# A change to a kernel

A Trainium2 kernel in raw Bass. Each change is traced through the code before it is run; then its result is given, and at the end why.

## The inputs

From the reference program:

~~~python
D_MODEL = 1024
BATCH = 1
SEQ = 256
DEPTH = 2
D_MIX = D_MODEL
D_FF = 2816
NSA_HEADS = 8
NSA_KV_GROUPS = 2
NSA_HEAD_DIM = 64
NSA_GROUP_SIZE = NSA_HEADS // NSA_KV_GROUPS
NSA_OUT = NSA_HEADS * NSA_HEAD_DIM
NSA_KV_DIM = NSA_KV_GROUPS * NSA_HEAD_DIM
CMP_BLOCK = 32
CMP_STRIDE = 16
SLC_BLOCK = 64
SLC_TOPK = 8
WINDOW = 512
Q_BLOCK = 128
POOL_WINDOWS = (2, 4, 8, 16)
POOL_GROUPS = 4
POOL_GROUP_DIM = 64
POOL_DIM = POOL_GROUPS * POOL_GROUP_DIM
GLA_HEADS = 4
GLA_KEY_DIM = 32
GLA_VAL_DIM = 64
GLA_GATE_RANK = 16
GLA_TAU = 16.0
GLA_CHUNK = 64
GLA_QK = GLA_HEADS * GLA_KEY_DIM
GLA_OUT = GLA_HEADS * GLA_VAL_DIM
IN_SPLITS = (NSA_OUT, NSA_KV_DIM, NSA_KV_DIM, NSA_KV_DIM, NSA_KV_DIM, NSA_KV_DIM, NSA_KV_DIM,
             3 * NSA_HEADS, POOL_DIM, GLA_QK, GLA_QK, GLA_OUT, GLA_GATE_RANK, GLA_OUT)
D_IN = NSA_OUT + 6 * NSA_KV_DIM + 3 * NSA_HEADS + POOL_DIM + 2 * GLA_QK + 2 * GLA_OUT + GLA_GATE_RANK
ALPHA = (2.0 * DEPTH) ** 0.25
LN_EPS = 1e-5
def setup_inputs(seed=0):
    out = dict(first_inputs(seed))
    for name, value in second_inputs(seed + 1).items():
        if name != "x":
            out[name + "_2"] = value
    return out
def setup_inputs(seed=0):
    import zlib
    import numpy as np
    out = dict(_drawn_inputs(seed))
    spreads = {}
    factors = {'cmp_pe': 3.684,
     'gla_ba': 3.363,
     'gla_norm_g': 3.501,
     'ada_b_2': 2.834,
     'ln_mix_b_2': 3.331,
     'ln_ffn_g_2': 8.388,
     'ln_ffn_b_2': 9.415,
     'mlstm_conv_b_2': 4.379,
     'mlstm_norm_w_2': 35.122,
     'mlstm_skip_2': 42.294,
     's5_lambda_re_2': 64.0,
     's5_lambda_im_2': 54.36,
     's5_b_re_2': 47.824,
     's5_b_im_2': 63.448,
     's5_c_re_2': 63.232,
     's5_c_im_2': 49.792,
     's5_log_dt_2': 40.752,
     's5_b_glu_2': 23.86,
     'ln_mix_g_2': 3.007}
    for name, (base, spread) in spreads.items():
        noise = np.random.default_rng([zlib.crc32(name.encode()), seed]).standard_normal(out[name].shape)
        drawn = base * np.exp(spread * noise) if base else spread * noise
        out[name] = __import__('jax').numpy.asarray(drawn.astype(out[name].dtype))
    for name, factor in factors.items():
        out[name] = (out[name] * factor).astype(out[name].dtype)
    return out
~~~

## The kernel

This version passes the check below. Parts that the changes do not touch are left out, as marked.

~~~python
from contextlib import ExitStack
import numpy as np
import concourse.bass as bass
from concourse import mybir
F32 = mybir.dt.float32
F32R = mybir.dt.float32r
U32 = mybir.dt.uint32
ALU = mybir.AluOpType
ACT = mybir.ActivationFunctionType
AX_X = mybir.AxisListType.X
P = 128
SEQ = 256
NT = SEQ // P
D = 1024
KD = D // P
DEPTH = 2
D_FF = 2816
CHUNK = 512
CHUNKS = [(c, min(CHUNK, D_FF - c)) for c in range(0, D_FF, CHUNK)]
NC = len(CHUNKS)
NG = NC * NT
# ... lines 22 to 34 left out
D_IN = sum(n for _, n in IN_SIZES)
# ... lines 36 to 48 left out
def shape_constants():
# ... lines 50 to 53 left out
    parts["ident"] = (p == f)
    parts["ones"] = np.ones((P, P))
# ... lines 56 to 90 left out
        self.sem, self.value = sem, 0
# ... lines 92 to 98 left out
        self.sem, self.names = sem, list(names)
# ... lines 100 to 106 left out
    def after(self, name, rep=0):
# ... lines 108 to 110 left out
        self.slot, self.landed, self.over, self.before = slot, landed, over, before
class Ring:
# ... lines 113 to 123 left out
        before, self.over[slot] = self.over[slot], [over, over]
        return Panel(slot, self.landed[slot][0], over, [b for i, b in enumerate(before) if b is not None and b not in before[:i]])
    def take_place(self, place, over):
        slot, at = divmod(place, 2)
        self.landed[slot][at] += 16
        before, self.over[slot][at] = self.over[slot][at], over
# ... lines 130 to 132 left out
        self.place, self.landed, self.before = place, landed, before
TAIL = SLOTS
UP_HALVES = 4 * NC - 2
MOD_LATE = {UP_HALVES - 1: NC - 2, UP_HALVES + 3: NC - 1}
# ... lines 137 to 140 left out
GATE_END = {(4 * c + 1 if c < NC - 1 else UP_HALVES - 2): c for c in range(NC)}
UP_END = {(4 * c + 3 if c < NC - 1 else UP_HALVES - 1): c for c in range(NC)}
# ... lines 143 to 146 left out
def build_program(nc, A, out, const_at, upto=None):
# ... lines 148 to 150 left out
def program(nc, A, out, const_at, stages, ctx):
    def sb(name, shape, dt=F32):
        return ctx.enter_context(nc.sbuf_tensor(name, shape, dt))
    def sem(name):
        return ctx.enter_context(nc.semaphore(name))
    psum = ctx.enter_context(nc.psum_tensor("psum", [P, 8, 512], F32))
    n_const = sum(n for _, n in const_at.values())
    consts = sb("consts", [P, n_const])
    def const(name):
        start, n = const_at[name]
        return consts[:, start:start + n]
    ident, ones = const("ident"), const("ones")
    x = sb("x", [P, NT, D])
    lnp = sb("lnp", [P, 3, D])
    bn = sb("bn", [P, NT, 2, 6])
    mv = sb("mv", [P, NT, 2])
    std = sb("std", [P, NT])
    rstd = sb("rstd", [P, NT])
    table_of = sb("table_of", [P, 1])
    eps = sb("eps", [P, 5])
    cols_a = sb("cols_a", [P, 120])
    cols_b = sb("cols_b", [P, 110])
    lam = sb("lam", [P, 96])
    pe_col = sb("pe_col", [P, DEPTH * 2, CMP_BLOCK])
    cond = sb("cond", [P, KD])
    w2bd = sb("w2bd", [P, DEPTH * 2, P])
    poolbd = sb("poolbd", [P, DEPTH * 2, P])
    gla_wa2 = sb("gla_wa2", [16, DEPTH, P])
    gla_norm = sb("gla_norm", [P, DEPTH, GLA_H * GLA_V])
# ... lines 180 to 189 stand in the diff
    y_dram = nc.dram_tensor("y_rows", [(EXPERTS - 1) * P, D], F32, kind="Internal").ap()
    rows_clear = sb("rows_clear", [P, 1])
    row_of_token = sb("row_of_token", [P, 2, NT], U32)
    ARENA = 18480
    places = (("ring", [P, SLOTS, SLOT]), ("tail", [P, HALF]), ("xT", [P, KD, SEQ]), ("z", [P, NT, D]), ("arena", [P, ARENA]))
    with ExitStack() as named:
        ring, tail, xT, z, arena = (named.enter_context(nc.sbuf_tensor(n, shape, F32)) for n, shape in places)
    ring_r, tail_r, xT_r, z_r, arena_r = (sb(n + "_r", shape, F32R) for n, shape in places)
# ... lines 198 to 211 left out
    cols_b_nat = cv.take(P)
    lam_nat = cv.take(P, parts=96)
    dt_nat = cv.take(2, parts=96)
    pe_nat = cv.take(DEPTH * 2, 2, HD, parts=CMP_BLOCK)
    ring_landed = [sem(f"ring_landed{i}") for i in range(SLOTS + 1)]
# ... lines 217 to 223 stand in the diff
    param_ready = sem("param_ready")
    dve_step, act_step, pool_step = sem("dve_step"), sem("act_step"), sem("pool_step")
    lnp_landed = sem("lnp_landed")
    first_tile_done = sem("first_tile_done")
    columns_done, x_columns = sem("columns_done"), sem("x_columns")
# ... lines 229 to 231 left out
    var_ready, std_ready = sem("var_ready"), sem("std_ready")
    x_ready = sem("x_ready")
    x_turned, xT_ready = sem("x_turned"), sem("xT_ready")
    upper_ready, lower_ready, halves_used = sem("upper_ready"), sem("lower_ready"), sem("halves_used")
    xh_ready, xl_ready = sem("xh_ready"), sem("xl_ready")
# ... lines 237 to 244 stand in the diff
    chosen, ranked, over_ready = sem("chosen"), sem("ranked"), sem("over_ready")
    x_stored, indexed, index_ready, rows_landed = sem("x_stored"), sem("indexed"), sem("index_ready"), sem("rows_landed")
    pick_ready, gathered, xg_ready = sem("pick_ready"), sem("gathered"), sem("xg_ready")
    xu_ready, xgh_ready = sem("xu_ready"), sem("xgh_ready")
    spread_ready, spread_turned, spread_copied = sem("spread_ready"), sem("spread_turned"), sem("spread_copied")
# ... lines 250 to 295 left out
    def s5_pe_order():
        names = []
        for n in range(S5_UNITS + 1):
            k, odd = divmod(n, 2)
# ... lines 300 to 323 left out
    def s5_dve_order():
        names = ["k_zero"]
        for n in range(S5_UNITS):
            k, odd = divmod(n, 2)
# ... lines 328 to 336 left out
    s5A = Events(sem("s5_act"), ["dt", "mag", "abs", "cos", "mag2", "phase0", "abs0", "rot0"] + [f"bt{i}" for i in range(4)] + s5_act_order() +
                 ["ones", "bias", "up0", "up1", "up2", "gelu1", "xh1", "up3", "sig00", "sig01"] +
# ... lines 339 to 390 left out
    def landed_half(pn, e=None):
        slot, at = divmod(pn.place, 2)
        n = pn.landed if e is None else e * STRIDE["landed"][slot][at] + pn.landed
        return (ring_landed, half_landed)[at][slot], n
    def place(pn, of=None):
        slot, at = divmod(pn.place, 2)
# ... lines 397 to 402 left out
        for dst, src in pieces:
            sp.dma_start(dst, src).then_inc(ring_landed[pn.slot], 16)
    def load_half(sp, pn, src, e=None):
# ... lines 406 to 412 left out
    cols_b_at = dict(ada_b=0, c=96, pool_scale=104, gla_ba=108)
# ... lines 414 to 416 left out
    def start_sp(sp):
        sp.dma_start(ident, A["consts"][:, 0:P]).then_inc(consts_landed, 16)
        sp.dma_start(x[:, :, :], A["x"].rearrange("b (t p) d -> p (b t) d", p=P)).then_inc(x_landed, 16)
    def start_act(act):
        def load(dst, src):
            load_param(act, params_landed, NPARAM, dst, src)
        load(cols_b_nat[0:96, :], A["ada_b_2"].rearrange("l (r p) -> (l r) p", p=P))
        load(cols_b_nat[96:104, :], A["c_2"].rearrange("b (r p) -> (b r) p", p=P))
        load(cols_b_nat[104:108, :], A["pool_scale"].rearrange("l (r p) -> (l r) p", p=P))
        load(cols_b_nat[108:110, :], A["gla_ba"])
        load(cols_a_nat[0:64, :], A["mlstm_conv_w_2"].rearrange("l k (r p) -> (l k r) p", p=P))
        load(cols_a_nat[64:80, :], A["mlstm_conv_b_2"].rearrange("l (r p) -> (l r) p", p=P))
        load(cols_a_nat[80:96, :], A["mlstm_norm_w_2"].rearrange("l (r p) -> (l r) p", p=P))
        load(cols_a_nat[96:112, :], A["mlstm_skip_2"].rearrange("l (r p) -> (l r) p", p=P))
        load(cols_a_nat[112:120, :], A["s5_d_2"].rearrange("l (r p) -> (l r) p", p=P))
        load(lam_nat[0:32, :], A["s5_lambda_re_2"].rearrange("l (s g) p -> (l s) (g p)", g=2))
        load(lam_nat[32:64, :], A["s5_lambda_im_2"].rearrange("l (s g) p -> (l s) (g p)", g=2))
    def columns_sp(sp):
        def load(dst, src):
            load_param(sp, params_landed, NPARAM, dst, src)
        load(dt_nat[64:96, :], A["s5_log_dt_2"].rearrange("l (s g) -> (l s) g", g=2))
        for i in range(2):
            load(pe_nat[:, :, i, :], A["cmp_pe"].rearrange("l v j d -> j (l v) d"))
    def mix_params_sp(sp):
# ... lines 441 to 451 stand in the diff
            load(poolbd[half, :, half], A["pool_w"].rearrange("l (t h) i o -> h i (l t) o", h=2)[i])
        load(gla_wa2[:, :, :], A["gla_wa2"].rearrange("l r n -> r l n"))
        for l in range(DEPTH):
            load(gla_norm[:, l, :], A["gla_norm_g"][l].partition_broadcast(P))
    def second_params_sp(sp):
        def load(dst, src):
            load_param(sp, second_params_landed, NSECOND, dst, src)
        for i, name in enumerate(("mlstm_wq_2", "mlstm_wk_2", "mlstm_wv_2")):
            load(qkv_w[:, i, :, :], A[name][0].rearrange("(t n) i o -> (n i) t o", n=P // QKV_BLOCK))
        load(gate_w[:, :, :], rows(A["mlstm_w_gates_2"][0]))
        load(gate_b[:, :], A["mlstm_b_gates_2"][0].partition_broadcast(P))
        load(router[:, :, :], rows(A["moe_router_2"][0]))
    def columns_act(act):
        act.wait_ge(param_cols, 4)
        act.copy(cols_a[:, :], psum[:, 0, 0:120]).then_inc(param_ready, 1)
        act.copy(cols_b[:, :], psum[:, 1, 0:110]).then_inc(param_ready, 1)
        act.copy(lam[:, :], psum[:, 2, 0:96]).then_inc(param_ready, 1)
        act.copy(pe_col[:, :, :], psum[:, 3, 0:4 * CMP_BLOCK].rearrange("p (v j) -> p v j", v=4)).then_inc(param_ready, 1)
        act.wait_ge(param_ready, 4)
        act.activation(cond[:, :], cols_b[:, 96:104], ACT.Silu).then_inc(param_ready, 1)
# ... lines 472 to 481 stand in the diff
        dve.memset(eps[:, 4:5], ROUND)
        dve.memset(eps[:, 2:3], RMS_EPS).then_inc(param_rows, 1)
    def columns_dve(dve):
        dve.wait_ge(params_landed, NPARAM[0])
        dve.tensor_copy(lam_nat[64:96, :].rearrange("s (g p) -> s g p", g=2),
                        dt_nat[64:96, :].unsqueeze(2).to_broadcast([32, 2, S5_P])).then_inc(param_rows, 1)
    def start_pe(pe):
        pe.wait_ge(consts_landed, 16)
        for _ in range(8):
            pe.matmul(psum[:, 4, 0:P], ident, ident, start=True, stop=True)
# ... lines 492 to 494 left out
    def columns_pe(pe):
        pe.wait_ge(params_landed, NPARAM[0])
        pe.wait_ge(param_rows, 2)
        pe.transpose(psum[:, 0, 0:120], cols_a_nat[0:120, :], ident[0:120, 0:120]).then_inc(param_cols, 1)
        pe.transpose(psum[:, 1, 0:110], cols_b_nat[0:110, :], ident[0:110, 0:110]).then_inc(param_cols, 1)
        pe.transpose(psum[:, 2, 0:96], lam_nat[:, :], ident[0:96, 0:96]).then_inc(param_cols, 1)
        for v in range(4):
            last = pe.transpose(psum[:, 3, v * CMP_BLOCK:(v + 1) * CMP_BLOCK],
                                pe_nat[:, v, :, :].rearrange("j a d -> j (a d)"), ident[0:CMP_BLOCK, 0:CMP_BLOCK])
        last.then_inc(param_cols, 1)
    def turn_x(pe, q, t):
# ... lines 506 to 508 left out
        for b in range(2):
# ... lines 510 to 513 left out
            for k in range(4):
                last = pe.transpose(psum[:, 2 * t + b, k * P:(k + 1) * P],
                                    x[:, t, (4 * b + k) * P:(4 * b + k + 1) * P], ident)
# ... lines 517 to 524 left out
    def modulate(eng, q, i):
        l, w = divmod(q - 6, 2)
        t, b = divmod(i, 2)
        eng.wait_ge(x_turned, 4 * q + i + 1)
        for k in range(4):
            dst, src = xT[:, 4 * b + k, t * P:(t + 1) * P], psum[:, i, k * P:(k + 1) * P]
            scale, shift = (mod_col[:, l, 3 * w + v, 4 * b + k:4 * b + k + 1] for v in (1, 0))
            if eng is nc.scalar:
                last = eng.activation(dst, src, ACT.Identity, scale=scale, bias=shift)
            else:
# ... lines 535 to 541 stand in the diff
        modulate(nc.vector, q, 3)
    def split_xT_dve(dve, q, t):
        for b in range(2):
            i = 2 * t + b
            part = slice(4 * b, 4 * b + 4), slice(t * P, (t + 1) * P)
            dve.wait_ge(xT_ready, 4 * q + i + 1)
# ... lines 548 to 553 left out
        part = slice(t * P, (t + 1) * P)
        dve.wait_ge(xh_ready, NT * n + t + 1)
        dve.tensor_tensor(xT_r[:, :, part], xT[:, :, part], xh[:, t, :, :], ALU.subtract).then_inc(xl_ready, 2)
    def keep_busy(pe, at, times):
        for _ in range(times):
            pe.matmul(psum[:, at, :], ones, const("bands")[:, 0:512], start=True, stop=True)
    def wait_xT(pe, q):
        pe.wait_ge(xT_ready, 4 * q + 4)
    def ln_pool(pool, m):
# ... lines 563 to 571 left out
        pool.dma_start(lnp[:, 0, :], g.partition_broadcast(P)).then_inc(lnp_landed, 16)
        pool.dma_start(lnp[:, 1, :], b.partition_broadcast(P)).then_inc(lnp_landed, 16)
        if m >= 6:
            pool.wait_ge(gate_stored, 16 * 8)
            pool.dma_start(lnp[:, 2, :], gate_dram[m - 6].partition_broadcast(P)).then_inc(lnp_landed, 16)
    def lnp_count(m):
        return 16 * (2 * (m + 1) + max(0, m - 5))
    def ln_dve(dve, step, m, source, ready, between=None, measured=None, own=None):
# ... lines 580 to 583 left out
        def residual(t):
# ... lines 585 to 588 left out
            if m >= 6:
                dve.tensor_tensor(z[:, t, :], y, lnp[:, 2, :], ALU.mult).then_inc(*step.one())
# ... lines 591 to 601 left out
        def center(t):
            dve.scalar_tensor_tensor(z[:, t, :], z[:, t, :], mv[:, t, 0:1], lnp[:, 0, :], ALU.subtract,
                                     ALU.mult).then_inc(*step.one())
        def scale(t):
# ... lines 606 to 609 left out
            dve.scalar_tensor_tensor(x[:, t, :], z[:, t, :], rstd[:, t:t + 1], lnp[:, 1, :], ALU.mult,
                                     ALU.add).then_inc(x_ready, 1)
        def measured_half(t, i):
            cols = slice(i * CHUNK, (i + 1) * CHUNK)
            y = source(t)[:, cols]
            if m >= 6:
                dve.tensor_tensor(z[:, t, cols], y, lnp[:, 2, cols], ALU.mult).then_inc(*step.one())
# ... lines 617 to 622 left out
        def scale_halves(t):
# ... lines 624 to 627 left out
            for i, signal in enumerate((x_columns, x_ready)):
                cols = slice(i * CHUNK, (i + 1) * CHUNK)
                dve.scalar_tensor_tensor(x[:, t, cols], z[:, t, cols], rstd[:, t:t + 1], lnp[:, 1, cols], ALU.mult,
# ... lines 631 to 658 left out
    def ln_act(act, m, t):
        half = m in (0, 2, 3, 5)
        if m == 0 and t == 0:
            act.wait_ge(param_rows, 1)
        act.wait_ge(var_ready, NT * m + t + 1)
        act.activation(std[:, t:t + 1], mv[:, t, 1:2], ACT.Sqrt,
                       bias=eps[:, 0:1] if half else eps[:, 1:2]).then_inc(std_ready, 1)
# ... lines 666 to 676 left out
    ada_acc = cv.take(CHUNK)
    ada_w = cv.take(2, KD, CHUNK // 2)
    ada_w_end = cv.at
    cv = Carve(ada_w_end - 2 * HALF)
    y_sum = cv.take(NT, D)
    y_end = cv.at
    late_gate = cv.take(NT, EXPERTS + 1)
# ... lines 684 to 690 stand in the diff
    hT_slots, hTl_slots = cv.take(FT, P), cv.take(FT, P)
    xg = cv.take(KD, P)
    xu = Carve(cv.at).take(KD, P)
    xgl = cv.take(KD, P)
    cv = Carve(cv.at)
# ... lines 696 to 704 left out
    class Pass:
        def __init__(self, key, tiles=NT, e=None):
# ... lines 707 to 711 left out
            self.first = key * NG if e is None else e * (NC * tiles) + 5 * NG
# ... lines 713 to 721 left out
        def banks(self, c, t):
            b = 2 * self.tiles * ((c + 1) % 2) + 2 * t
            return psum[:, b, :], psum[:, b + 1, :]
        def groups(self, c):
            return self.first + self.tiles * (c + 1)
        def before(self, g, lag=2):
            v = self.first + (g - lag + 1)
            return v if not isinstance(v, int) or v > 0 else None
    def half_of(i):
        if i < UP_HALVES:
            c, j = divmod(i, 4)
            return ("g", c, j) if j < (2 if c < NC - 1 else 1) else ("u", c, j - (2 if c < NC - 1 else 1))
        return "d", 2 * (i - UP_HALVES), 0
    def ffn_sp(sp, key, wg, wu, wd, e=None):
        for i in range(FFN_HALVES):
# ... lines 737 to 739 left out
            else:
                c0, w = CHUNKS[c]
                k = slice(j * KD // 2, (j + 1) * KD // 2) if c < NC - 1 else slice(0, KD)
# ... lines 743 to 745 left out
                columns_sp(sp)
            if (key, i) == (0, 5):
                mix_params_sp(sp)
            if (key, i) == (1, 5):
                second_params_sp(sp)
# ... lines 751 to 757 stand in the diff
            lhs, lhs_low = parts
            pe.matmul(dst, lhs_low, rhs, start=start, stop=False)
            pe.matmul(dst, lhs, rhs, start=False, stop=False)
            return pe.matmul(dst, lhs, rhs_low, start=False, stop=stop)
        def two(dst, parts, rhs, start):
# ... lines 763 to 765 left out
        def half_up(i):
# ... lines 767 to 769 left out
            k0, nk = (4 * j, 4) if c < NC - 1 else (0, KD)
# ... lines 771 to 774 left out
            if tiles == 1 and i < 2:
                dst = r.banks(c, 0)[0][:, 0:w]
# ... lines 777 to 787 left out
            for t in range(tiles):
                dst = r.banks(c, t)[0 if is_gate else 1][:, 0:w]
# ... lines 790 to 792 left out
            for t in range(tiles):
                dst = r.banks(c, t)[0 if is_gate else 1][:, 0:w]
# ... lines 795 to 797 left out
        def opening():
# ... lines 799 to 804 left out
            def products(i, t, x_part, w_parts, start=False, stop=False):
                dst = r.banks(0, t)[i // 2][:, 0:w]
# ... lines 807 to 913 left out
        def turn(c):
            for t in range(tiles):
                g = tiles * c + t
                pe.wait_ge(h_ready, r.first + (g + 1))
                for f in range(CHUNKS[c][1] // P):
# ... lines 919 to 938 stand in the diff
                c = i // 4
                if tiles == NT and e is not None and c == 0:
                    pe.wait_ge(moe_added, e + 1)
                if c >= 2:
# ... lines 943 to 948 stand in the diff
            if r.n == 0 and i == 0:
                pe.wait_ge(xl_ready, 4)
            if i == 4 and r.n == 0:
                pe.wait_ge(param_ready, 4)
            if r.n is not None and r.n > 0 and i < 3:
                if i == 0:
                    opening()
            elif r.n is not None and i >= FFN_HALVES - UPPERS:
                if i == FFN_HALVES - 1:
                    last_halves()
            else:
                (half_up if i < UP_HALVES else half_down)(i)
            if i in GATE_END and GATE_END[i] > 0 or i == UP_HALVES:
                c = GATE_END[i] - 1 if i in GATE_END else NC - 1
# ... lines 963 to 968 stand in the diff
                columns_pe(pe)
            if i == 4 * 2 + 3 and tiles == 1 and r.last:
                turn_spread(pe)
            if i == 4 * 3 + 1 and tiles == 1 and not r.last:
                index_pe(pe, e + 1)
# ... lines 974 to 977 left out
        if has_mod:
            pe.wait_ge(mod_ready, (r.n + 1) * NC)
    def upper_act(act, r, i):
        act.wait_ge(*landed_half(PN[r.key, i], r.e))
        before = PN[r.key, "upper"][i // 2].before if r.e is None and i < UPPERS else []
# ... lines 983 to 998 left out
    def ffn_act(act, r):
        tiles = r.tiles
        def silu(c):
            w = CHUNKS[c][1]
            for t in range(tiles):
# ... lines 1004 to 1009 left out
                act.activation(act_g[:, g % 2, 0:w], r.banks(c, t)[0][:, 0:w], ACT.Silu).then_inc(act_ready, 1)
        def copy_h(c):
            nf = CHUNKS[c][1] // P
            for t in range(tiles):
                act.wait_ge(h_turned, r.first + (tiles * c + t + 1))
                act.copy(r.hT[:, 4 * c:4 * c + nf, t * P:(t + 1) * P],
                         r.banks(c, t)[0][:, 0:nf * P].rearrange("p (f n) -> p f n", f=nf)).then_inc(hT_ready, 1)
        for i in range(FFN_HALVES):
# ... lines 1018 to 1030 left out
            if i == UP_HALVES + 1:
                copy_h(NC - 1)
# ... lines 1033 to 1050 left out
    def ffn_dve(dve, step, r):
        tiles = r.tiles
        def hidden(c):
# ... lines 1054 to 1056 left out
            for t in range(tiles):
# ... lines 1058 to 1062 left out
                dve.tensor_tensor(h[:, g % 2, 0:w], act_g[:, g % 2, 0:w], r.banks(c, t)[1][:, 0:w], ALU.mult)\
                   .then_inc(h_ready, 1)
        def lower_h(c):
            nf = CHUNKS[c][1] // P
            for t in range(tiles):
                part = slice(4 * c, 4 * c + nf), slice(t * P, (t + 1) * P)
                dve.wait_ge(hT_ready, r.first + (tiles * c + t + 1))
                dve.tensor_tensor(r.hTl[:, part[0], part[1]],
                                  r.banks(c, t)[0][:, 0:nf * P].rearrange("p (f n) -> p f n", f=nf),
                                  r.hT[:, part[0], part[1]], ALU.subtract).then_inc(hL_ready, 1)
        has_mod = r.n is not None and r.n < 4
        for i in range(FFN_HALVES):
            if i == UP_HALVES - 1 and r.e is None:
                lower_h(NC - 2)
# ... lines 1077 to 1084 left out
            elif r.e is not None:
                with dve.If(r.e < EXPERTS - 1):
                    lower_dve(dve, r.next(), i + 2 - FFN_HALVES)
            if i - 1 in GATE_END and GATE_END[i - 1] > 0 or i == UP_HALVES + 1:
                c = GATE_END[i - 1] - 1 if i - 1 in GATE_END else NC - 1
                if i != UP_HALVES - 1 or r.e is not None:
# ... lines 1091 to 1096 stand in the diff
                if has_mod and i in MOD_LATE:
                    mod_out(dve, r.n, MOD_LATE[i], mod_sums(r, MOD_LATE[i]))
                hidden(UP_END[i])
                if has_mod:
                    ada(dve, step, r.n, UP_END[i], 0)
                    ada(dve, step, r.n, UP_END[i], 1)
# ... lines 1103 to 1120 left out
    def ada(dve, step, n, c, j):
        i = n * NC + c
        if i == 0 and j == 0:
            dve.wait_ge(param_ready, 5)
        if i > 0 and j == 0:
            dve.wait_ge(mod_done, i)
        dve.wait_ge(ada_landed[j], 16 * (i + 1))
        sums = ada_acc[:, j * (CHUNK // 2):(j + 1) * (CHUNK // 2)]
        for k in range(KD):
            src = ada_w[:, j, k, :]
            if k == 0:
                ins = dve.tensor_scalar(sums, src, cond[:, k:k + 1], None, ALU.mult)
            else:
                ins = dve.scalar_tensor_tensor(sums, src, cond[:, k:k + 1], sums, ALU.mult, ALU.add)
            if k < KD - 1:
                ins.then_inc(*step.one())
                dve.wait_ge(*step.now())
# ... lines 1138 to 1157 stand in the diff
            if i > 0:
                pool.wait_ge(ada_ready, 2 * i - 1 + j)
            c0 = a * CHUNK + j * (CHUNK // 2)
            pool.dma_start(ada_w[:, j, :, :], rows(A["ada_w_2"][l])[:, :, c0:c0 + CHUNK // 2]).then_inc(ada_landed[j], 16)
    def gate_pool(pool, n):
        for c in range(NC):
            i = n * NC + c
            if c == 0:
                load_ada(pool, i)
            if c < NC - 1:
# ... lines 1168 to 1178 stand in the diff
    vv = cv.take(2, NT, P)
    gates = cv.take(NT, 3 * HEADS)
    zc = cv.take(2, 2, SEQ)
    g1 = cv.take(2, CMP_STRIDE)
    g1rep = cv.take(HEADS, CMP_STRIDE)
# ... lines 1184 to 1264 left out
    def mix_pe(pe, l, q):
# ... lines 1266 to 1294 left out
        def turn_p(i):
            t, b, r0, nr, nk, at = unit(i)
            pe.wait_ge(*mixV.after(f"p{i}", l))
            for g in range(GROUPS):
                for j in range(nr):
                    for kt in range(t + 1):
                        from_, to = g * CHUNK + j * nk + kt * P, kt * nr * P + j * P
                        mm = pe.transpose(bank(at + g)[:, to:to + P], p_sb[:, i % 2, from_:from_ + P], ident)
# ... lines 1303 to 1353 left out
        for t in range(NT):
            mm = pe.transpose(bank(5)[:, t * P:(t + 1) * P], gl_kd[:, t * P:(t + 1) * P], ident)
# ... lines 1356 to 1367 left out
        for n, dst in enumerate((half(5, 1), half(4, 0), half(5, 0))):
# ... lines 1369 to 1401 left out
        for v in range(2):
            for j in range(CMP_BLOCK):
                late, pos = divmod(j, CMP_STRIDE)
# ... lines 1405 to 1458 left out
        for t in range(NT):
            mm = pe.transpose(bank(2)[:, t * P:(t + 1) * P], pc[:, t, :, :].rearrange("p h n -> p (h n)"), ident)
        mm.then_inc(*mixP.inc("pcT", l))
        pe.wait_ge(*mixA.after("pcT", l))
        for t in range(NT):
            for j in range(2):
                mm = pe.transpose(bank(2)[:, (2 * t + j) * P:(2 * t + j + 1) * P], oC[:, t, j * P:(j + 1) * P], ident)
# ... lines 1466 to 1479 left out
    def mix_act(act, step, l):
# ... lines 1481 to 1487 left out
        act.activation(gl_abs, gl_abs, ACT.Ln, bias=1.0).then_inc(*mixA.inc("ln1", l))
# ... lines 1489 to 1513 left out
        act.activation(ss_std[:, :, :], ss[:, :, :], ACT.Sqrt, bias=eps[:, 2:3], scale=1.0 / GLA_V)\
           .then_inc(*mixA.inc("ss_std", l))
        def exps(i):
            t, b, r0, nr, nk, at = unit(i)
            act.wait_ge(*mixV.after(f"m{i}", l))
            for g in range(GROUPS):
                for j in range(nr):
                    u = g * nr + j
                    ins = act.activation(p_sb[:, i % 2, u * nk:(u + 1) * nk], bank(at + g)[:, j * nk:(j + 1) * nk], ACT.Exp,
                                         bias=nmax[:, i, u:u + 1], accum_out=rsum[:, i, u:u + 1])
# ... lines 1524 to 1556 left out
        for i in range(2):
            ins = act.mul(xh[:, :, 4 + i, :], bank(0)[:, i * SEQ:(i + 1) * SEQ].rearrange("p (t n) -> p t n", t=NT), cols_b[:, 104 + 2 * l + i:105 + 2 * l + i])
# ... lines 1559 to 1571 left out
    def mix_dve(dve, step, l):
# ... lines 1573 to 1579 left out
        dve.tensor_scalar(gl_min, bank(0)[:, SEQ:2 * SEQ], cols_b[:, 108 + l:109 + l], None, ALU.add)\
# ... lines 1581 to 1714 left out
        for i in range(2):
            ins = dve.scalar_tensor_tensor(xT_r[:, 4 + i, :].rearrange("p (t n) -> p t n", t=NT),
                                           bank(0)[:, i * SEQ:(i + 1) * SEQ].rearrange("p (t n) -> p t n", t=NT),
                                           cols_b[:, 104 + 2 * l + i:105 + 2 * l + i], xh[:, :, 4 + i, :], ALU.mult, ALU.subtract)
# ... lines 1719 to 1734 left out
    def mix_pool(pool, step, l):
# ... lines 1736 to 1739 left out
        pool.tensor_copy(ident_r, ident)
# ... lines 1741 to 1868 left out
    def mlstm_pe(pe):
# ... lines 1870 to 1932 left out
        for j in range(8):
            t, c4 = divmod(j, 4)
# ... lines 1935 to 1952 left out
        pe.matmul(bank(7)[:, f0 + ML_HEADS:f0 + 2 * ML_HEADS], ones, logf[:, 0, :], start=True, stop=False)
# ... lines 1954 to 1957 left out
        for j in range(NP2):
# ... lines 1959 to 1962 left out
            if j == 5:
                pe.wait_ge(*mlV.after("diag"))
                for t, to in enumerate((4, 7)):
                    mm = pe.matmul(bank(to), ones, diag[:, t, :, :].rearrange("p h n -> p (h n)"), start=True, stop=True)
# ... lines 1967 to 1977 left out
        for t in range(NT):
# ... lines 1979 to 1981 left out
            for i in range(ML_HEADS * (t + 1)):
                mm = pe.transpose(ml_turned(t)[:, i * P:(i + 1) * P], sd[t][:, i * P:(i + 1) * P], ident)
# ... lines 1984 to 1994 left out
        def turn_h(t, i):
            pe.wait_ge(*(mlV.after(f"hn{t}") if i < 2 else mlV.after(f"hs{t}{i - 2}")))
            for c in range(4):
                ct = 4 * i + c
                mm = pe.transpose(bank(4 * t + i % 2)[:, c * P:(c + 1) * P], hn[:, t, ct * P:(ct + 1) * P], ident)
# ... lines 2000 to 2002 left out
        def high_out(t, i):
            pe.wait_ge(*mlA.after(f"yh{t}{i}"))
            for k in range(4):
                j, at = divmod(k, 2)
# ... lines 2007 to 2014 left out
        def low_out(t, i):
# ... lines 2016 to 2019 left out
            for k, half in order:
                j, at = divmod(k, 2)
# ... lines 2022 to 2047 left out
    def mlstm_act(act, step):
# ... lines 2049 to 2055 left out
        for j in range(NP2):
# ... lines 2057 to 2061 left out
            for i in (2 * j, 2 * j + 1):
                ins = act.activation(xc[:, i, :], xc[:, i, :], ACT.Silu, bias=col_a("conv_b", i))
# ... lines 2064 to 2071 left out
        act.activation(logf[:, :, :], logf[:, :, :], ACT.Ln, bias=1.0).then_inc(*mlA.inc("ln1"))
# ... lines 2073 to 2076 left out
        for t in range(NT):
            nk = P * (t + 1)
            act.wait_ge(*mlV.after(f"m{t}"))
            for hh in range(ML_HEADS):
                ins = act.activation(sd[t][:, hh * nk:(hh + 1) * nk], sd[t][:, hh * nk:(hh + 1) * nk], ACT.Exp,
                                     bias=ml_neg[:, t, hh:hh + 1])
# ... lines 2083 to 2093 left out
        def deviation(t):
            act.wait_ge(*mlV.after(f"mv{t}"))
            act.activation(ml_std[:, t, :], ml_v2[:, t, :], ACT.Sqrt, bias=eps[:, 1:2]).then_inc(*mlA.inc(f"hstd{t}"))
# ... lines 2097 to 2109 left out
    def mlstm_dve(dve, step):
# ... lines 2111 to 2168 left out
        def copy_v(j):
            t, c4 = divmod(j, 4)
# ... lines 2171 to 2189 left out
        for t in range(NT):
            ins = dve.tensor_tensor(diag[:, t, :, :], ident.unsqueeze(1).to_broadcast([P, ML_HEADS, P]),
# ... lines 2192 to 2222 left out
        def moments(n):
            t, hh = divmod(n, ML_HEADS)
# ... lines 2225 to 2317 left out
        for i, part in enumerate(("re", "im")):
# ... lines 2319 to 2322 left out
    def s5_discrete_act(act):
# ... lines 2324 to 2329 left out
        act.activation(l_cos, l_cos, ACT.Sin, scale=-TURN, bias=eps[:, 3:4]).then_inc(*s5A.inc("cos"))
# ... lines 2331 to 2364 left out
    def s5_scale_b_dve(dve, step, piece):
# ... lines 2366 to 2369 left out
        later, part = divmod(piece, 2)
# ... lines 2371 to 2376 left out
        ins = dve.tensor_tensor(wide[:, part, :, :, :], b_t1.unsqueeze(2).to_broadcast([P, S5_T, 2, S5_H]), own, ALU.mult)
# ... lines 2378 to 2386 left out
    def s5_unit(n):
        k, u = divmod(n, 2)
# ... lines 2389 to 2395 left out
    def s5_sp(sp):
        sp.wait_ge(halves_used, 5 * FFN_HALVES)
        for i, part in enumerate(("re", "im")):
# ... lines 2399 to 2404 left out
        for i in range(4):
            h_, value = divmod(i, 2)
# ... lines 2407 to 2432 left out
    def s5_angles(act, k):
        if k > 0:
            act.wait_ge(*s5A.after(f"rot{k - 1}"))
        for j in range(QUAD):
            turns = turn[:, QUAD * k + j:QUAD * k + j + 1]
            act.activation(phase[:, j, :], steps, ACT.Identity, scale=turns)
            ins = act.activation((whole if k > 0 else whole_first)[:, j, :], steps, ACT.Identity, scale=turns, bias=eps[:, 4:5])
# ... lines 2440 to 2444 left out
    def s5_rotations(act, k):
# ... lines 2446 to 2453 left out
        act.activation(r[:, 0, :, :], r[:, 0, :, :], ACT.Sin, scale=-TURN, bias=eps[:, 3:4]).then_inc(*s5A.inc(f"rot{k}"))
    def s5_copy_b(act, i):
        act.wait_ge(*s5P.after(f"bt{i}"))
        half, which = divmod(i, 4)
        act.copy(BT[:, which // 2, which % 2, 4 * half:4 * half + 4, :], bank(turned_b(i)).rearrange("p (k n) -> p k n", n=P))\
           .then_inc(*s5A.inc(f"bt{i}"))
    def s5_act(act, step):
# ... lines 2461 to 2498 left out
        act.copy(glu_ones, ones[0:1, :]).then_inc(*s5A.inc("ones"))
        act.wait_ge(bias_landed, 16)
        act.copy(bias_hi, z_row[0:1, :]).then_inc(*s5A.inc("bias"))
# ... lines 2502 to 2516 left out
        part = slice(k1 - KD // 2, k1)
# ... lines 2518 to 2537 left out
    def s5_dve(dve, step):
# ... lines 2539 to 2586 left out
        dve.wait_ge(*s5A.after("bias"))
# ... lines 2588 to 2595 left out
    def gated_dve(dve, step, h_, t):
# ... lines 2597 to 2602 left out
        link(dve.tensor_tensor(gate, gate, lnp[:, 2, cols], ALU.mult))
# ... lines 2604 to 2618 left out
    def turn_b(pe, i):
        half, which = divmod(i, 4)
        for k in range(4):
            s0 = QUAD * (4 * half + k)
            mm = pe.transpose(bank(turned_b(i))[:, k * P:(k + 1) * P],
                              (b_wide, b_next)[which // 2][:, which % 2, s0:s0 + QUAD, :, :].rearrange("p s g h -> p (s g h)"),
                              ident)
# ... lines 2626 to 2629 left out
    def s5_pe(pe):
# ... lines 2631 to 2652 left out
        def turn_c(k):
# ... lines 2654 to 2658 left out
            for i in range(2):
                mm = pe.transpose(bank(7)[:, i * P:(i + 1) * P], c_nat[:, i, k, :], ident)
# ... lines 2661 to 2671 left out
        def inputs(n):
            k, u = divmod(n, 2)
# ... lines 2674 to 2687 left out
        for n in range(S5_UNITS + 1):
            k, odd = divmod(n, 2)
# ... lines 2690 to 2708 left out
        def biased(p, t):
            h_, is_value = divmod(p, 2)
# ... lines 2711 to 2753 left out
    def route_pe(pe, q):
# ... lines 2755 to 2767 left out
        pe.matmul(bank(6)[:, EXPERTS:2 * EXPERTS], ones, r_sel[:, 0, :], start=True, stop=False)
        pe.matmul(bank(6)[:, EXPERTS:2 * EXPERTS], const("upto"), r_sel[:, 1, :], start=False, stop=True)
        for t in range(NT):
            mm = pe.matmul(bank(6)[:, 2 * EXPERTS:3 * EXPERTS], ones, r_sel[:, t, :], start=t == 0, stop=t == NT - 1)
# ... lines 2772 to 2856 left out
    def turn_rows(pe, e):
        pe.wait_ge(rows_landed, 16 * e)
        for k in range(KD):
            mm = pe.transpose(bank(6 + k // 4)[:, (k % 4) * P:(k % 4 + 1) * P], x_rows[:, k * P:(k + 1) * P], ident)
# ... lines 2861 to 2870 left out
    def gathered_dve(dve, e, parts=(0, 1), ready=None):
        dve.wait_ge(*((gathered, e + 1) if ready is None else ready))
        for part in parts:
            for k in range(4 * part, 4 * part + 4):
                ins = dve.tensor_scalar(xu[:, k, :], bank(6 + k // 4)[:, (k % 4) * P:(k % 4 + 1) * P],
                                        mod_col[:, 1, 4, k:k + 1], mod_col[:, 1, 3, k:k + 1], ALU.mult, ALU.add)
            ins.then_inc(xu_ready, 1)
    def gathered_act(act, e, parts=(0, 1)):
        for part in parts:
# ... lines 2880 to 2882 left out
        for part in parts:
# ... lines 2884 to 2886 left out
    def turn_spread(pe):
        pe.wait_ge(spread_ready, 1)
        pe.wait_ge(xg_ready, 2 * EXPERTS)
        for t in range(NT):
            mm = pe.transpose(bank(6)[:, t * P:(t + 1) * P], spread[:, t, :], ident)
# ... lines 2892 to 2903 left out
        for i, dst in enumerate((z, y_sum)):
# ... lines 2905 to 2911 left out
    def summed_dve(dve, piece):
        t, which = divmod(piece, 3)
# ... lines 2914 to 2916 left out
        elif which == 1:
            dve.wait_ge(sums_ready, 3 * t + 1)
            ins = dve.tensor_tensor(z[:, t, :], z[:, t, :], lnp[:, 2, :], ALU.mult)
# ... lines 2920 to 2960 left out
    def last_dve(dve, step):
# ... lines 2962 to 2974 left out
        def center(t):
            dve.wait_ge(var_ready, NT * 9 + t + 1)
            dve.scalar_tensor_tensor(z[:, t, :], z[:, t, :], mv[:, t, 0:1], lnp[:, 0, :], ALU.subtract, ALU.mult)\
               .then_inc(*step.one())
        def scale(t):
            dve.wait_ge(std_ready, NT * 9 + t + 1)
            link(dve.reciprocal(rstd[:, t:t + 1], std[:, t:t + 1]))
            dve.scalar_tensor_tensor(x[:, t, :], z[:, t, :], rstd[:, t:t + 1], lnp[:, 1, :], ALU.mult, ALU.add)\
               .then_inc(x_ready, 1)
        for half in range(2):
            cols = slice(half * 512, (half + 1) * 512)
            dve.wait_ge(*((half_done, EXPERTS) if half == 0 else (halves_used, (5 + EXPERTS) * FFN_HALVES)))
            dve.tensor_tensor(y_scaled[:, cols], acc(0, half), lnp[:, 2, cols], ALU.mult).then_inc(last_scaled, 1)
# ... lines 2988 to 3082 left out
        for st, earlier, later in zip(stages, [""] + stages, stages[1:] + [""]):
# ... lines 3084 to 3163 left out
        for st, earlier, later in zip(stages, [""] + stages, stages[1:] + [""]):
# ... lines 3165 to 3232 left out
        for st, earlier, later in zip(stages, [""] + stages, stages[1:] + [""]):
# ... lines 3234 to 3275 left out
def prepare(nc, inputs, upto=None):
    const_at, consts = shape_constants()
    arrays = {"in_" + name: np.ascontiguousarray(inputs[name]) for name in INPUTS}
    arrays["in_consts"] = consts
    A = {name[3:]: nc.dram_tensor(name, a.shape, mybir.dt.from_np(a.dtype), kind="ExternalInput").ap()
         for name, a in arrays.items()}
# ... lines 3282 to 3291 left out
~~~

## The check

Each version is built for the chip and then run in the instruction-level simulator with its race detector on. The run must end, and the outputs must be finite and agree with the reference within bounds. A version can fail by a data race, a semaphore race, a deadlock, NaN or inf, wrong values, a read of memory that it has not written, or a refusal by the build. The simulator fills memory that was never written with NaN and refuses most reads of bytes that still belong to an earlier tile. The race detector takes semaphore waits and drains, with what follows from them, as order. Queue order serves between TensorE's matmuls and transposes, except in the row-tile case below; on another engine it does not order a compute instruction's write after an earlier compute instruction's read, whatever the distance. It also counts as data races, when nothing orders them, two engines on one PSUM bank and 32-partition quadrant, reads included; two matmuls from different row tiles of one tiling mode into one bank and quadrant; and two Pool instructions in which different Q7 cores both read or both write the same 16 partitions, the cores being counted from each operand's start partition. A wait on an engine's compute instruction covers its earlier compute instructions. Most reads of SBUF or PSUM bytes last written under another tensor's name are refused, padding included.

## Change 1, to the kernel above

~~~diff
--- before.py
+++ after.py
@@ -180,10 +180,11 @@
     qkv_w = sb("qkv_w", [P, 3, ML_T, QKV_BLOCK])
     gate_w = sb("gate_w", [P, 3 * ML_T, 2 * ML_HEADS])
     gate_b = sb("gate_b", [P, 2 * ML_HEADS])
-    one_row = sb("one_row", [P, 7])
     over = sb("over", [1, 1], mybir.dt.int32)
     router = sb("router", [P, KD, EXPERTS])
     mod_col = sb("mod_col", [P, DEPTH, 6, KD])
+    mod_row = sb("mod_row", [P, 2, P])
+    mod_nat = sb("mod_nat", [64 + 6 * KD, P])
     token_of_slot = sb("token_of_slot", [P, 1], U32)
     x_dram = nc.dram_tensor("x_rows", [SEQ, D], F32, kind="Internal").ap()
     gate_dram = nc.dram_tensor("gate_rows", [4, D], F32, kind="Internal").ap()
@@ -217,7 +218,7 @@
     half_landed = [sem(f"half_landed{i}") for i in range(SLOTS - 1)]
     ring_freed = [sem(f"ring_freed{i}") for i in range(SLOTS + 1)]
     x_landed, consts_landed, params_landed = sem("x_landed"), sem("consts_landed"), sem("params_landed")
-    params_clear, row_clear = sem("params_clear"), sem("row_clear")
+    params_clear = sem("params_clear")
     mix_params_landed, second_params_landed = sem("mix_params_landed"), sem("second_params_landed")
     param_rows = sem("param_rows")
     param_cols = sem("param_cols")
@@ -237,8 +238,8 @@
     act_ready, h_ready = sem("act_ready"), sem("h_ready")
     h_turned, hT_ready, hL_ready = sem("h_turned"), sem("hT_ready"), sem("hL_ready")
     ada_landed = [sem(f"ada_landed{j}") for j in range(2)]
-    ada_ready, mod_done, mod_ready, gate_row_ready, gate_stored = (
-        sem("ada_ready"), sem("mod_done"), sem("mod_ready"), sem("gate_row_ready"), sem("gate_stored"))
+    ada_ready, mod_done, mod_ready, gate_stored = sem("ada_ready"), sem("mod_done"), sem("mod_ready"), sem("gate_stored")
+    mod_landed, mod_turned, mod_cols = sem("mod_landed"), sem("mod_turned"), sem("mod_cols")
     b_landed, c_landed, bias_landed = sem("b_landed"), sem("c_landed"), sem("bias_landed")
     route_done, routed, route_exp = sem("route_done"), sem("routed"), sem("route_exp")
     first_gathered = sem("first_gathered")
@@ -441,11 +442,11 @@
         def load(dst, src):
             load_param(sp, mix_params_landed, NMIX, dst, src)
         ada_b = A["ada_b_2"].rearrange("l (v r f n) -> l v f r n", v=6, f=4, n=P)
+        load(consts[:, P:], A["consts"][:, P:])
+        sp.wait_ge(params_clear, 3)
         for l in range(DEPTH):
             for w in range(2):
-                load(gate_rows[:, 4 * l + 2 * w:4 * l + 2 * w + 2, :], ada_b[l, 2 + 3 * w])
-        load(consts[:, P:], A["consts"][:, P:])
-        sp.wait_ge(params_clear, 2)
+                load(gate_rows[0:P:32, 4 * l + 2 * w:4 * l + 2 * w + 2, :], ada_b[l, 2 + 3 * w])
         for i in range(2):
             half = slice(i * HD, (i + 1) * HD)
             load(w2bd[half, :, half], A["cmp_w2"].rearrange("l v i o -> i (l v) o"))
@@ -472,10 +473,8 @@
     def start_pool(pool):
         pool.memset(w2bd[:, :, :], 0.0).then_inc(params_clear, 1)
         pool.memset(poolbd[:, :, :], 0.0).then_inc(params_clear, 1)
+        pool.memset(lnp[:, 2, :], 0.0).then_inc(params_clear, 1)
     def start_dve(dve):
-        dve.memset(one_row[:, :], 0.0).then_inc(row_clear, 1)
-        dve.wait_ge(row_clear, 1)
-        dve.memset(one_row[:, 3:4], 1.0)
         dve.memset(eps[:, 0:1], 4.0 * LN_EPS)
         dve.memset(eps[:, 1:2], LN_EPS)
         dve.memset(eps[:, 3:4], np.pi / 2)
@@ -535,7 +534,7 @@
                 last = eng.tensor_scalar(dst, src, scale, shift, ALU.mult, ALU.add)
         last.then_inc(xT_ready, 1)
     def modulate_act(act, q, t):
-        act.wait_ge(mod_ready, 24)
+        act.wait_ge(mod_cols, (q - 6) // 2 + 1)
         for i in ((0, 1), (2,))[t]:
             modulate(nc.scalar, q, i)
     def modulate_dve(dve, q):
@@ -684,7 +683,7 @@
     expert_gate = late_gate[:, :, 1:]
     route = cv.take(NT, 128)
     y_low_at = cv.at
-    gate_rows = lnp[0:4, 2, :].rearrange("p (a n) -> p a n", a=8)
+    gate_rows = lnp[:, 2, :].rearrange("p (a n) -> p a n", a=8)
     xh = z_r[:, :, :].rearrange("p t (k n) -> p t k n", k=KD)
     upper = [ring_r[:, 3, 0:HALF], ring_r[:, 3, HALF:], tail_r[:, :]]
     cv = Carve(of=arena_r)
@@ -751,7 +750,14 @@
     def mod_sums(r, c):
         if c >= NC - 2:
             return r.banks(NC - 1, 1)[1][:, (c - NC + 4) * P:(c - NC + 5) * P]
-        return r.banks(c, 0)[1]
+        return r.banks(c, 0)[1][:, 0:P]
+    def is_gate_piece(i):
+        return i % 12 // 2 in (2, 5)
+    def column_pieces(i):
+        return sum(not is_gate_piece(j) for j in range(i))
+    MOD_LAYER = {2: 0, 4: 1}
+    def mod_columns(r):
+        return r.banks(1, 0)[1][:, 2 * P:2 * P + 6 * KD]
     def ffn_pe(pe, r):
         key, e, tiles = r.key, r.e, r.tiles
         def three(dst, parts, rhs, rhs_low, start, stop):
@@ -919,20 +925,17 @@
                     mm = pe.transpose(r.banks(c, t)[0][:, f * P:(f + 1) * P], h[:, g % 2, f * P:(f + 1) * P], ident)
                 mm.then_inc(h_turned, 1)
         def mod(c):
-            l, a = divmod(r.n * NC + c, 12)
-            v, part = divmod(a, 2)
             dst = mod_sums(r, c)
             pe.wait_ge(ada_ready, 2 * (r.n * NC + c + 1))
             pe.wait_ge(mix_params_landed, NMIX[0])
-            if v in (2, 5):
-                pe.wait_ge(param_rows, 1)
-                for f in range(4):
-                    mm = pe.matmul(dst[0:4, :], one_row[:, 3 - f:7 - f], ada_acc[:, f * P:(f + 1) * P], start=f == 0, stop=f == 3)
-                mm.then_inc(mod_done, 1)
-            else:
-                for f in range(4):
-                    mm = pe.matmul(dst[:, f:f + 1], ada_acc[:, f * P:(f + 1) * P], ones[:, 0:1], start=True, stop=True)
-                mm.then_inc(mod_done, 1)
+            for f in range(4):
+                mm = pe.matmul(dst[32 * f:32 * f + 32, :], ones[:, 0:32], ada_acc[:, f * P:(f + 1) * P], start=True, stop=True)
+            mm.then_inc(mod_done, 1)
+        def turn_mod():
+            l = MOD_LAYER[r.n]
+            pe.wait_ge(mod_landed, 16 * column_pieces(12 * (l + 1)))
+            pe.transpose(mod_columns(r), mod_nat[64 * l:64 * l + 48, :], ident[64 * l:64 * l + 48, 64 * l:64 * l + 48])\
+              .then_inc(mod_turned, 1)
         has_mod = r.n is not None and r.n < 4
         for i in range(FFN_HALVES):
             if i < UP_HALVES and i % 4 == 0:
@@ -943,6 +946,8 @@
                     pe.wait_ge(hL_ready, r.groups(c - 2))
                     if has_mod:
                         pe.wait_ge(mod_ready, r.n * NC + c - 1)
+                    if r.n in MOD_LAYER and c == 3:
+                        pe.wait_ge(mod_cols, MOD_LAYER[r.n] + 1)
             if i >= UP_HALVES:
                 c = (i - UP_HALVES) // 2
                 pe.wait_ge(hL_ready, r.groups(max(c, NC - 2)) if tiles == NT and c < NC - 1 else r.groups(c))
@@ -963,6 +968,8 @@
                 turn(c)
                 if has_mod and c < NC - 2:
                     mod(c)
+                if r.n in MOD_LAYER and c == 1:
+                    turn_mod()
             if has_mod and i in MOD_LATE:
                 mod(MOD_LATE[i])
             if i == 2 and r.n == 0:
@@ -1091,6 +1098,8 @@
                     lower_h(c)
                 if has_mod and c < NC - 2:
                     mod_out(dve, r.n, c, mod_sums(r, c))
+                if r.n in MOD_LAYER and c == 1:
+                    mod_columns_dve(dve, r)
             if has_mod and i - 1 in MOD_LATE and MOD_LATE[i - 1] == NC - 1:
                 mod_out(dve, r.n, NC - 1, mod_sums(r, NC - 1))
             if i in UP_END:
@@ -1138,20 +1147,28 @@
             else:
                 ins.then_inc(ada_ready, 1)
     def mod_out(dve, n, c, sums):
-        l, a = divmod(n * NC + c, 12)
+        i = n * NC + c
+        l, a = divmod(i, 12)
         v, part = divmod(a, 2)
-        i = n * NC + c
         dve.wait_ge(mod_done, i + 1)
-        if v in (2, 5):
+        if is_gate_piece(i):
             j = 2 * (2 * l + v // 3) + part
             if j == 0:
                 dve.wait_ge(mix_params_landed, NMIX[0])
-            dve.scalar_tensor_tensor(gate_rows[:, j, :], sums[0:4, :], 1.0, gate_rows[:, j, :], ALU.add, ALU.add)\
+            dve.scalar_tensor_tensor(gate_rows[:, j, :], sums, 1.0, gate_rows[:, j, :], ALU.add, ALU.add)\
                .then_inc(mod_ready, 1)
         else:
-            bias = cols_b[:, l * 48 + a * 4:l * 48 + a * 4 + 4]
-            dve.scalar_tensor_tensor(mod_col[:, l, v, part * 4:part * 4 + 4], sums[:, 0:4],
-                                     1.0 if v in (1, 4) else 0.0, bias, ALU.add, ALU.add).then_inc(mod_ready, 1)
+            k = column_pieces(i)
+            if k >= 2:
+                dve.wait_ge(mod_landed, 16 * (k - 1))
+            dve.tensor_copy(mod_row[:, k % 2, :], sums).then_inc(mod_ready, 1)
+    def mod_columns_dve(dve, r):
+        l = MOD_LAYER[r.n]
+        dve.wait_ge(mod_turned, l + 1)
+        for v in (0, 1, 3, 4):
+            ins = dve.scalar_tensor_tensor(mod_col[:, l, v, :], mod_columns(r)[:, v * KD:(v + 1) * KD], 1.0 if v in (1, 4) else 0.0,
+                                           cols_b[:, l * 48 + v * KD:l * 48 + (v + 1) * KD], ALU.add, ALU.add)
+        ins.then_inc(mod_cols, 1)
     def load_ada(pool, i):
         l, a = divmod(i, 12)
         for j in range(2):
@@ -1168,11 +1185,14 @@
                 load_ada(pool, i + 1)
             l, a = divmod(i, 12)
             v, part = divmod(a, 2)
-            if v in (2, 5):
+            pool.wait_ge(mod_ready, i + 1)
+            if is_gate_piece(i):
                 j = 2 * (2 * l + v // 3) + part
-                pool.wait_ge(mod_ready, i + 1)
                 pool.dma_start(gate_dram[j // 2, part * CHUNK:(part + 1) * CHUNK].rearrange("(f n) -> f n", n=P),
-                               gate_rows[:, j, :]).then_inc(gate_stored, 16)
+                               gate_rows[0:P:32, j, :]).then_inc(gate_stored, 16)
+            else:
+                k = column_pieces(i)
+                pool.dma_start(mod_nat[l * 64 + a * 4:l * 64 + a * 4 + 4, :], mod_row[0:P:32, k % 2, :]).then_inc(mod_landed, 16)
     cv = Carve()
     qT = cv.take(REP, SEQ)
     kT = cv.take(2, SEQ)
~~~

### Trace

1. Hunks in order.
- Buffers: `one_row` is removed. `mod_row` [128,2,128] and `mod_nat` [112,128] are added.
- Semaphores: `row_clear` and `gate_row_ready` go; `mod_landed`, `mod_turned`, `mod_cols` come.
- `mix_params_sp`: the `consts` load comes first, then a wait for `params_clear` 3, then gate biases into partitions 0, 32, 64, 96.
- `start_pool`: memset of `lnp[:, 2, :]`. `start_dve`: the `one_row` memsets go.
- `modulate_act`: waits `mod_cols` instead of `mod_ready` 24.
- `gate_rows`: all 128 partitions. `mod_sums`: 128 columns.
- `ffn_pe`: four 32-row matmuls per piece; `turn_mod` into columns 256..303 of `banks(1, 0)[1]`; an added wait at c == 3.
- `mod_out`, `mod_columns_dve`, `gate_pool`: column pieces pass PSUM to `mod_row` to `mod_nat` to PSUM to `mod_col`.

2. Removed waits. `row_clear` ordered only the two `one_row` memsets, both gone. `param_rows` 1 in `mod` guarded `one_row`, also gone. `columns_pe` still waits `param_rows` 2, supplied by the `eps` memset and the `lam_nat` copy. Nothing is lost.

3. Does the `lnp` memset collide with the bias loads? The third `params_clear` increment sits on that memset, and `sp.wait_ge(params_clear, 3)` precedes the loads. DVE then waits for all of `NMIX[0]` at j == 0. The rows between multiples of 32 hold 0, so the full 128-partition `scalar_tensor_tensor` reads written bytes. It has one PSUM input, which is legal. The later overwrite of `lnp[:, 2, :]` waits `gate_stored` 128, all 8 stores. That wait is on a total, so no mix of increments can meet it early.

4. Are the new matmuls legal? Outputs start at partitions 0, 32, 64, 96 with M = 32 and N = 128. The stationary operand is `ones[:, 0:32]` with K = 128, so there is one row tile and four column tiles. `start=True` clears only the quadrant written. All 128 partitions of `sums` are therefore written, and `tensor_copy` to `mod_row` reads no stale PSUM. For c = 4 and 5 the columns are 256..383 and 384..511 of the last chunk's bank, as before.

5. How is `mod_row` reused? Column pieces are i = 0,1,2,3,6,7,8,9 in layer 0, so k = 0..7; layer 1 gives k = 8..15. DVE:
`if k >= 2: dve.wait_ge(mod_landed, 16 * (k - 1))`.
Run:
- i = 0, k = 0: no wait; copy into slot 0, `mod_ready` 1; Pool starts DMA 0, +16 on completion.
- i = 1, k = 1: no wait; copy into slot 1, `mod_ready` 2; Pool starts DMA 1, +16 on the same semaphore.
- i = 2, k = 2: waits `mod_landed` 16, then overwrites slot 0, the source of DMA 0.
Question: can only DMA 0 supply the 16? Pool waits between the DMAs are `mod_ready` and, inside `load_ada`, `ada_ready`. Neither observes DMA 0's completion. DMA 1 starts after the copy for k = 1, with no dependence on DMA 0 having landed.

6. Does the common Pool queue order the completions? The Trainium skill's DMA page says completion is not FIFO per issuing engine, that sixteen engines each post one increment, and that two DMAs in flight on one semaphore can fill a count before the earlier has landed; it asks for one semaphore per in-flight slot. So `mod_landed` 16 could be met by a mixture of DMA 0 and DMA 1 increments, unless another wait of DVE already shows that DMA 0 has landed. Without such a wait DVE's overwrite of slot 0 would lack an order after DMA 0's read.

7. Middle and last trips. At k = 3 the wait is 32: DMAs 0 and 1 are needed while DMA 2 may be in flight. At k = 8 it is 112. At k = 15 it is 224 with DMA 14 outstanding. Every trip from k = 2 on has a wait of this form. The layer 0 wait in `turn_mod` is 16 * 8 = 128 at n = 2, c = 1, when DMA 8 (piece 12) may already run. At n = 4 it is 256, the total, and is sound.

8. Who writes `mod_nat` before `turn_mod`? The DMA writes rows `l * 64 + a * 4` to +4 for non-gate a only. Gate pieces a = 4, 5, 10, 11 leave rows 16..23 and 40..47 unwritten, likewise 80..87 and 104..111. The name is new and the diff has no memset of it. `pe.transpose(mod_columns(r), mod_nat[64 * l:64 * l + 48, :], ...)` reads all 48 rows, so it reads 16 that were never written. DVE uses only v in (0, 1, 3, 4), but the read itself takes place. If the transpose worked as a product with identity, NaN times 0 would also spread to the used columns.

9. Does anything order `turn_mod` against DVE in that bank? At n = 2, c = 1 PE runs `mod(1)` into columns 0..127 of `banks(1, 0)[1]` and raises `mod_done` to 14. DVE `mod_out` waits for 14 and reads that bank. PE goes straight to `turn_mod`, whose only wait, `mod_landed` 128, concerns layer 0. The transpose writes columns 256..303 of the same bank, all quadrants, beside the DVE read. The PSUM page counts that as a collision even at disjoint columns. This is a data race. At n = 4 there is no `mod`, so that visit is clean.

10. Is the next use of that bank guarded? c = 3 uses the same banks as c = 1, and PE waits `mod_cols` 1 or 2 there. `mod_columns_dve` signals on its last instruction, which covers the earlier three. The four writes go to disjoint columns. `modulate_act` waits `mod_cols` 1 or 2, matching l. These close. No waiting cycle appears: DVE reaches `mod_out` for a piece before any `ada` step whose load Pool issues behind that piece's `mod_ready` wait.

11. Ranking. Three suspected faults remain. The suspected `mod_landed` wait comes at the third piece of the first feed-forward pass (n = 0, k = 2), and no order links DMAs 0 and 1. The unwritten rows and the bank conflict both arise only at n = 2, c = 1. The forecast is a failure, most likely reported as a semaphore race on `mod_landed`; if same-queue DMA increments were accepted as ordered, the bank race or the unwritten rows would stop it instead.

Verdict before the run: it fails with a semaphore race (chance of passing: 3 in 100).

### Result

The version failed with a data race.

~~~text
PsumBankConflict: PSUM bank conflict (core 0): DVE READ(psum) and the earlier PE WRITE(psum) both use PSUM bank 1, partitions 0-31, and nothing orders them: the earlier instruction is PE instruction #2733 and engine DVE is only synchronized with PE instructions through #2732.
Prior Instruction I-10620 :  PE Matmult wait:S[mod_landed]>=128 out=[dt.float32@psum_set+768:[[4096, 128], [1, 48]]] in=[dt.float32@consts_set:[[3456, 48], [1, 48]], dt.float32@mod_nat_set:[[128, 48], [1, 128]]] start_tensor_calc=True stop_tensor_calc=True is_transpose=True tile_size=(64, 128) tile_position=(0, 0)  update:S[mod_turned]++1
Current Instruction I-4860 : DVE TensorCopy wait:S[mod_landed]>=128 out=[dt.float32@mod_row_set+128:[[256, 128], [1, 128]]] in=[dt.float32@psum_set+512:[[4096, 128], [1, 128]]]  update:S[mod_ready]++1
~~~

## Trying a fix

Step 9 found this fault. PE #2733 is the transpose in `turn_mod`, at psum+768 in bank 1; the DVE `TensorCopy` at psum+512 is `mod_out` for piece 13, synchronized only through #2732, the last `mod` matmul. The c == 3 entry already waits `mod_ready` 14. The patch guards against what steps 5 and 8 raised too.

~~~diff
--- before.py
+++ after.py
@@ -472,4 +472,5 @@
         act.activation(cond[:, :], cols_b[:, 96:104], ACT.Silu).then_inc(param_ready, 1)
     def start_pool(pool):
+        pool.memset(mod_nat[:, :], 0.0)
         pool.memset(w2bd[:, :, :], 0.0).then_inc(params_clear, 1)
         pool.memset(poolbd[:, :, :], 0.0).then_inc(params_clear, 1)
@@ -948,4 +949,5 @@
                         pe.wait_ge(mod_ready, r.n * NC + c - 1)
                     if r.n in MOD_LAYER and c == 3:
+                        turn_mod()
                         pe.wait_ge(mod_cols, MOD_LAYER[r.n] + 1)
             if i >= UP_HALVES:
@@ -969,6 +971,4 @@
                 if has_mod and c < NC - 2:
                     mod(c)
-                if r.n in MOD_LAYER and c == 1:
-                    turn_mod()
             if has_mod and i in MOD_LATE:
                 mod(MOD_LATE[i])
@@ -1193,4 +1193,6 @@
             else:
                 k = column_pieces(i)
+                if k > 0:
+                    pool.wait_ge(mod_landed, 16 * k)
                 pool.dma_start(mod_nat[l * 64 + a * 4:l * 64 + a * 4 + 4, :], mod_row[0:P:32, k % 2, :]).then_inc(mod_landed, 16)
     cv = Carve()
~~~

At n = 2 the transpose now follows the wait on `mod_ready` 14, so DVE has read bank 1; at n = 4 there is no such read. Pool's added wait lets only one `mod_landed` DMA be in flight, and the memset reaches the first `mod_nat` DMA through `params_clear`, the loads and `mod_ready`. DVE now sits longer in `mod_columns_dve`; PE reaches `turn_mod` before half 12, which DVE has already lowered, so no cycle appears. Left-out lines keep some risk. Chance of passing: 82 in 100.

The patched version passed the check.

The version passed with the three mends together; it was not run on a chip. Moving `turn_mod` behind the wait for `mod_ready` 14 orders the reported pair and gives up the transpose's earlier place, right after `mod(1)`. Pool's wait lets only one `mod_landed` DMA be in flight. No run tested any of the three alone. The forecast partly guesses at left-out lines. A wait for `mod_ready` 14 inside `turn_mod` at n = 2, with the call left in its old place, would also order the pair; it was not run.

## Why change 1 failed

Two engines may not be in one bank and quadrant together, even at disjoint columns, unless something orders them. The check states this, and so does the Trainium skill's PSUM page. It measured a TensorE write against a VectorE read as an error with wrong data, so on a chip the values read could be wrong when the two overlap. Before the change, `mod(c)` made the last write there, and `mod_out` waits for exactly that write through `mod_done`.

The trace in hindsight. Step 9 found the exact pair. Step 11 went wrong by ranking the `mod_landed` waits above it, "most likely reported as a semaphore race". The failing run went past the k = 2 wait at n = 0 without such a report and stopped at the bank pair. The patched version changes that order, so its pass does not show whether the check would have objected later. By the DMA page the k = 2 wait is covered: before it DVE has waited `ada_landed` for `load_ada(2)`, which Pool issued after DMA 0, and on the Pool queue each of the 16 engines posts its increment only after its earlier writes. The bank pair was an explicit rule of the check, with no ordering line at all, and deserved first place.

Step 8 is right that rows 16 to 23 and 40 to 47 of `mod_nat` have no writer in the failing version. That run passed the transpose without refusing the read. Its message shows `is_transpose=True`, and the unwritten rows land in the columns of v = 2 and 5, which `for v in (0, 1, 3, 4)` never reads. The claim that NaN "would also spread to the used columns" has no support from the runs, and the patched version clears the rows. The runs do not show what an fp32 transpose does with such values on a chip.

Step 11 is also wrong that the unwritten rows arise only at n = 2, c = 1: `MOD_LAYER` has n = 4 too, where `turn_mod` reads rows 80 to 87 and 104 to 111.

To carry over. When a new PE write is placed in spare columns of a PSUM bank after a matmul whose semaphore releases another engine to read that bank, check that the reader's wait covers the new write too, or that the new write waits for the read. Such a pair can be what stops the run even where another suspected hazard lies earlier in the program.
